# A change to a kernel

A Trainium2 kernel in Tile. Each change is traced through the code before it is run; then its result is given, and at the end why.

## The inputs

From the reference program:

~~~python
D_MODEL = 2048
BATCH = 1
SEQ = 512
DEPTH = 1
DEC_BATCH = 8
DEC_SEQ = 16
PAST_LEN = 512
CHUNK = 64
Q_BLOCK = 128
FOX_HEADS = 8
FOX_HEAD_DIM = 128
FOX_WIDTH = FOX_HEADS * FOX_HEAD_DIM
GDN_HEADS = 8
GDN_DK = 128
GDN_DV = 128
GDN_KEY_WIDTH = GDN_HEADS * GDN_DK
GDN_VAL_WIDTH = GDN_HEADS * GDN_DV
GDN_CONV_CH = 2 * GDN_KEY_WIDTH + GDN_VAL_WIDTH
CONV_W = 4
PLE_DIM = 256
LN_EPS = 1e-5
RMS_EPS = 1e-6
FOX_SCALE = FOX_HEAD_DIM ** -0.5
GDN_SCALE = GDN_DK ** -0.5
DEEPNORM_ALPHA = (2 * DEPTH) ** 0.25
DEEPNORM_BETA = (8 * DEPTH) ** -0.25
SEGMENTS = (FOX_WIDTH, FOX_WIDTH, FOX_WIDTH, FOX_HEADS, FOX_WIDTH,
            GDN_CONV_CH, GDN_HEADS, GDN_HEADS, GDN_VAL_WIDTH,
            D_MODEL, D_MODEL)
SPLIT_IDX = tuple(int(i) for i in np.cumsum(SEGMENTS)[:-1])
N_IN = int(sum(SEGMENTS))
kernel_name = 'fox_gdn_parallel_streaming_encoder'
~~~

The reference program's inputs, by name, type and shape:

~~~text
x_prompt: float32 [1, 512, 2048]
x_sample: float32 [8, 16, 2048]
cache_fox_k: float32 [1, 8, 512, 8, 128]
cache_fox_v: float32 [1, 8, 512, 8, 128]
cache_fox_logf: float32 [1, 8, 512, 8]
state_gdn_conv: float32 [1, 8, 3, 3072]
state_gdn: float32 [1, 8, 8, 128, 128]
p_prompt: float32 [1, 1, 512, 256]
p_sample: float32 [1, 8, 16, 256]
w_in: float32 [1, 2048, 12312]
fox_f_bias: float32 [1, 8]
gdn_conv_w: float32 [1, 4, 3072]
gdn_a_log: float32 [1, 8]
gdn_dt_bias: float32 [1, 8]
gdn_norm_w: float32 [1, 128]
w_out_fox: float32 [1, 1024, 2048]
w_out_gdn: float32 [1, 1024, 2048]
w_out: float32 [1, 2048, 2048]
ln_g: float32 [1, 2048]
ln_b: float32 [1, 2048]
w_pl_proj: float32 [1, 256, 2048]
w_pl_gate: float32 [1, 2048, 2048]
pl_norm_w: float32 [1, 2048]
~~~

## The kernel

This version passes the check below. Parts that the changes do not touch are left out, as marked.

~~~python
from collections import deque
from contextlib import ExitStack
import numpy as np
import concourse.bass as bass
import concourse.tile as tile
from concourse import mybir
F32 = mybir.dt.float32
F32R = mybir.dt.float32r
BF16 = mybir.dt.bfloat16
I32 = mybir.dt.int32
AF = mybir.ActivationFunctionType
ALU = mybir.AluOpType
AX = mybir.AxisListType
P = 128
DM = 2048
T = 640
NPT = 512
HALF = 320
# ... lines 19 to 27 left out
RMS_EPS = 1e-6
# ... lines 29 to 38 left out
class Kernel:
# ... lines 40 to 53 left out
        self.lanes, self.every = [], 2
        self.banks, self.read, self.nbanks = [], {}, 3
        self.now = 0
# ... lines 57 to 87 left out
    def lane(self, dry=False):
        q = {"gens": deque(), "wake": 0, "t": 0.0, "dry": dry}
        self.lanes.append(q)
        return q
    def tick(self):
        self.now += 1
        for q in self.lanes:
            if q["gens"] and q["wake"] <= self.now and q["t"] <= self.clock and (
                    q["dry"] or not self.paced or (self.now % self.every == 0 and self.banks_free())):
                self.step(q)
    def step(self, q):
        while q["gens"]:
            try:
                n, q["t"] = self.watch(q["gens"][0])
                q["wake"] = self.now + n
                return
            except StopIteration:
                q["gens"].popleft()
    def until(self, cond):
        while not cond():
            self.clock += 0.88
            self.tick()
    def par(self, *gens):
        live = [[g, 0, 0.0] for g in gens]
        while live:
            for e in list(live):
                if e[1] <= self.now and e[2] <= self.clock:
                    try:
                        n, e[2] = self.watch(e[0])
                        e[1] = self.now + n
# ... lines 118 to 131 left out
    def zt(self, shape, tag, bufs=1, name=None):
        return self.zp.tile(shape, F32, tag=tag, name=name or tag, bufs=bufs)
    def rsqrt(self, x, n, name, t=None, y=None):
# ... lines 135 to 140 left out
        for _ in range(3):
# ... lines 142 to 145 left out
    def plan(self):
# ... lines 147 to 149 left out
        self.wsums, self.later = {}, [*self.short, *range(n - 32, n - 16, 2), *range(n - 16 + self.GATES, n, 2)]
        while c < n:
            if c in self.short:
                for x in ("S2", "b"):
                    self.wsums[c, x] = self.tc.dram_tile([P, 1024], F32, name=f"ws{c}{x}")
# ... lines 155 to 160 left out
            if c in self.later:
                for x in ("S1", "S2", "b", "S3"):
                    self.wsums[c, x] = self.tc.dram_tile([P, 1024], F32, name=f"ws{c}{x}")
                for i, key in enumerate(((c, 0), (c, "S2"), (c, 1), (c, "b"), (c, "S1"), (c + 1, 1), (c, "S3"))):
                    self.halves.append((*key, "wr", 2))
                    self.ops += [("p", key, p, ((c, i), p)) for p in range(2)]
                c += 2
                continue
            if self.PAIR0 <= c < self.PAIR0 + self.PAIRS * 2:
                self.halves += [(c, 0, "wr", 4), (c + 1, 0, "wr", 4), (c + 1, 1, "sr", 3), (c, 1, "wr", 3)]
                o = [("p", (c, 0), 0),
                     ("s", (c, "S1"), (c + 1, 0), (c + 1, 1), ALU.add),
                     ("s", (c, "S2"), (c, "S1"), (c, 0), ALU.subtract),
                     ("p", (c, "S2"), 1),
                     ("s", (c + 1, 0), (c, 0), (c + 1, 0), ALU.subtract),
                     ("p", (c, 1), 2),
                     ("s", (c, "S2"), (c, 1), (c, "S2"), ALU.subtract),
# ... lines 178 to 185 left out
            cs = range(c, c + (2 if c == 0 else 1))
            for p in range(4):
                for x in cs:
                    if p % 2 == 0:
                        self.halves.append((x, p // 2, "wr", 2))
                    self.ops.append(("p", (x, p // 2), p % 2, (x, p)))
            c += len(cs)
# ... lines 193 to 198 stand in the diff
    def w_tile(self):
        c, hf, tag, uses = self.halves[self.nh]
        self.nh += 1
        self.raw[c, hf] = [self.w_new(tag), uses, tag]
        return c, hf
    def w_dma(self, half, lo=0, hi=1024):
        c, hf = half
        src = self.wsums[half] if half in self.wsums else self.i["w"][2 * c + hf]
        self.nc.sync.dma_start(out=self.raw[half][0][:, lo:hi], in_=src[:, lo:hi])
    def w_load(self):
        self.w_dma(self.w_tile())
    def weight_sums(self, tiles, pairs, waits):
        nc = self.nc
        q = tiles[0].shape[-1]
        if len(waits) > 3:
            yield waits[3]
        for c in self.later[pairs]:
            w, short = self.i["w"], c in self.short
            size = 512 if short else 1024
            for p in range(0, size, q):
                sl = slice(p, min(p + q, size))
                up = slice(sl.start + 512, sl.stop + 512)
                b, d, a, e = (t[:, 0:sl.stop - p] for t in tiles)
                src = [w[2 * c + 1][:, sl], w[2 * c + 1][:, up], w[2 * c][:, sl], w[2 * c][:, up]] if short else \
                    [w[2 * c + 2 + i % 2 - i // 2 * 2][:, sl] for i in range(4)]
                for t, x in zip((b, d, a, e), src):
                    nc.sync.dma_start(out=t, in_=x)
                yield waits[0]
                for n, (o, x, y, op) in enumerate(((d, b, d, ALU.add), (b, a, b, ALU.subtract), (a, d, a, ALU.subtract),
                                                   (e, e, a, ALU.subtract))):
                    nc.gpsimd.tensor_tensor(out=o, in0=x, in1=y, op=op)
                    if n == 1:
                        yield 1
                yield waits[1]
                for x, t in (("S1", d), ("b", b), ("S2", a), ("S3", e)):
                    o = {"S1": "S2", "S3": "b"}.get(x, x) if short else x
                    nc.sync.dma_start(out=self.wsums[c, o][:, sl if o == x else up], in_=t)
                yield waits[2]
    def w_free(self, tag):
        return sum(v[1] > 0 for v in self.raw.values() if v[2] == tag) < 3
    def w_use(self, key):
        e = self.raw[key]
        e[1] -= 1
        if e[1] == 0 and self.now >= 16:
            self.rest = self.now + self.LATE
        return e[0]
    def w_sum(self, key, a, b, op):
        x, y = self.w_use(a), self.w_use(b)
        if key not in (a, b):
            self.raw[key] = [self.w_new("sr"), 3 if key[1] == "S1" else 5, "sr"]
        self.nc.vector.tensor_tensor(out=self.raw[key][0], in0=x, in1=y, op=op)
    def w_piece(self):
        nc = self.nc
        _, key, p, to = self.ops[self.no]
        self.no += 1
        self.np += 1
        src = self.w_use(key)[:, p * 512:p * 512 + 512]
# ... lines 256 to 264 stand in the diff
            return
        o = self.ops[self.no]
        if o[0] == "s":
            if o[2] in self.raw and o[3] in self.raw and (o[1] in self.raw or self.w_free("sr")):
                self.no += 1
                self.w_sum(*o[1:])
# ... lines 271 to 276 stand in the diff
    def split(self, src):
        nc = self.nc
        hi = self.xp.tile([P, T + 2], F32R, tag="xh", name="xh", bufs=KT)[:, 0:T]
        lo = self.xp.tile([P, T + 2], F32R, tag="xl", name="xl", bufs=KT)[:, 0:T]
        nc.scalar.copy(out=hi, in_=src)
        nc.vector.tensor_tensor(out=lo, in0=src, in1=hi.bitcast(F32), op=ALU.subtract)
        return hi, lo
    def split_scaled(self, src, g, pair):
        nc = self.nc
        hi = self.xp.tile([P, T + 2], F32R, tag="xh", name="xh", bufs=KT)
        lo = self.xp.tile([P, T + 2], F32R, tag="xl", name="xl", bufs=KT)
        nc.gpsimd.tensor_copy(out=hi[:, 0:2], in_=pair)
        nc.gpsimd.tensor_tensor(out=lo[:, 0:2], in0=pair, in1=hi[:, 0:2].bitcast(F32), op=ALU.subtract)
        nc.scalar.mul(hi[:, 2:], src, g)
        nc.vector.scalar_tensor_tensor(out=lo[:, 2:], in0=src, scalar=g, in1=hi[:, 2:].bitcast(F32), op0=ALU.mult,
                                       op1=ALU.subtract)
# ... lines 293 to 304 left out
    def column(self, cols=1, each=None, groups=((0, 16),), after=None, base=None, done=None):
# ... lines 306 to 308 left out
        for n0, n1 in groups:
            ps = [tuple(self.gps(x.stop - x.start) for x in self.cut) for _ in range(cols)]
# ... lines 311 to 325 left out
    def wide(self, banks, fin, after=None):
# ... lines 327 to 329 left out
        for s in range(16):
# ... lines 331 to 333 left out
            for t, ps in enumerate(banks):
                if t:
                    self.w_ahead()
                sl = slice(t * P, (t + 1) * P)
# ... lines 338 to 346 left out
    def pair(self, xf, fin, each=None, uv=None, half=False):
# ... lines 348 to 350 left out
        u, v = uv or (self.zt([P, HALF], "u"), self.zt([P, HALF], "v"))
        banks = {}
        def run(i, form, bank, more=False):
# ... lines 354 to 357 left out
            for k in range(last + 1):
# ... lines 359 to 361 left out
                if half and ((c, i), 0) not in self.wq:
                    self.until(lambda: (self.w_ahead(), ((c, i), 0) in self.wq)[1])
                wh, wl = self.wq[(c, i), k // 4]
                w = slice((k % 4) * P, (k % 4) * P + P)
# ... lines 366 to 424 left out
        for hf in range(2):
# ... lines 426 to 555 left out
    def fox_dec(self, h, q, k):
# ... lines 557 to 568 left out
        xd = self.zt([P, T], "xd")
# ... lines 570 to 589 left out
        nc.tensor.transpose(pt[:, 0:P], xd[:, NPT:T], self.ident)
# ... lines 591 to 593 left out
        while self.qkdone[0] < h:
# ... lines 595 to 607 left out
        self.on = self.zt([P, P], "sq", 1, "on")
# ... lines 609 to 614 left out
    def fox_out(self, h, sg, og):
# ... lines 616 to 618 left out
        nc.vector.tensor_tensor(out=og[:, NPT:T], in0=pt[:, 0:P], in1=sg[:, NPT:T], op=ALU.mult)
        nc.sync.dma_start(out=self.ogd[h], in_=og)
        self.outdone = h
        yield 2
    def fox_pro(self, h, q, k, qp, kp, sg):
# ... lines 624 to 627 left out
        def scores(i):
# ... lines 629 to 632 left out
            else:
                self.mm3(s[:, 0:w], [x[:, (i - 1) * P:i * P] for x in qp], kp, slice(0, w), True, True)
            xs = self.zt([P, NPT], "xs", 2)
            nc.vector.scalar_tensor_tensor(out=xs[:, 0:w], in0=nb[:, 0:w], scalar=self.colT[:, i, h:h + 1],
                                           in1=s[:, 0:w], op0=ALU.subtract, op1=ALU.add)
            nc.vector.tensor_tensor(out=xs[:, i * P:w], in0=xs[:, i * P:w], in1=self.cb[:, C_MP:C_MP + P], op=ALU.add)
            return xs
        xs, pT, og = [scores(0)], None, None
        def output(i):
# ... lines 642 to 646 left out
            sl = slice(i * P, (i + 1) * P)
            nc.vector.tensor_tensor(out=og[:, sl], in0=ops[:, 0:P], in1=sg[:, sl], op=ALU.mult)
# ... lines 649 to 656 left out
        def rest():
# ... lines 658 to 662 left out
            self.ends["gens"].append(self.fox_out(h, sg, og))
        for i in range(4):
            if i:
                if i == 2:
                    while self.outdone < h - 1:
                        yield 2
                    og = self.zt([P, T], "og")
# ... lines 670 to 676 left out
            yield from self.softmax(xs[i], P * (i + 1))
            yield 2
        self.chunks["gens"].append(rest())
    def scale_e(self, re):
        nc = self.nc
        tags, e = [("kt", 3), ("vr", 3), ("lt", 2), ("qk", 3)], {}
        def load(n):
            e[n] = self.zt([P, T], *tags[n % 4], "es")
            nc.sync.dma_start(out=e[n], in_=self.ed[n])
# ... lines 686 to 693 stand in the diff
            nc.vector.scalar_tensor_tensor(out=e[n], in0=e[n], scalar=self.plw[:, n:n + 1], in1=re, op0=ALU.mult,
                                           op1=ALU.mult)
            yield 2
            nc.sync.dma_start(out=self.es[n], in_=e[n])
        yield 2
        self.scaled = True
# ... lines 700 to 711 stand in the diff
        nc.gpsimd.tensor_copy(out=self.tails[:, ct, 0:3], in_=strip[:, NPT:NPT + 3])
        nc.gpsimd.tensor_copy(
            out=self.tails[:, ct, 3:27].rearrange("p (b r) -> p b r", r=3),
            in_=strip[:, NPT + 3:SW].rearrange("p (b r) -> p b r", r=19)[:, :, 16:19])
        y = self.zt([P, SW], "cy")
        nc.scalar.mul(y[:, 0:CV], strip[:, 0:CV], tp[:, 4 * ct:4 * ct + 1])
        yield -1
        for i in range(1, 4):
            nc.vector.scalar_tensor_tensor(out=y[:, 0:CV], in0=strip[:, i:i + CV],
                                           scalar=tp[:, 4 * ct + i:4 * ct + i + 1], in1=y[:, 0:CV],
# ... lines 722 to 727 left out
        while self.done[c] < h - (2, 1, 3)[c]:
# ... lines 729 to 737 left out
    def gdn(self, h, kq, v):
        nc, cb = self.nc, self.cb
        while not self.scaled or self.chdone < h - 3 or min(self.ready) < h:
# ... lines 741 to 744 left out
        kt = self.zt([P, 5, P], "kt", 3)
        vr = self.zt([P, 5, P], "vr", 3)
        pk, pd = self.sps(), self.sps()
        for t in range(4):
            nc.tensor.transpose(pk[:, t * P:(t + 1) * P], kq[:, 0, t * P:(t + 1) * P], self.ident)
        nc.tensor.transpose(pd[:, 0:P], kq[:, 0, NPT:T], self.ident)
        nc.tensor.transpose(pd[:, P:2 * P], v[:, NPT:T], self.ident)
        nc.tensor.transpose(pd[:, 2 * P:3 * P], kq[:, 1, NPT:T], self.ident)
        nc.scalar.copy(out=kt[:, 0:4, :], in_=pk.rearrange("p (a b) -> p a b", b=P))
        nc.scalar.copy(out=kt[:, 4, :], in_=pd[:, 0:P])
        nc.scalar.copy(out=vr[:, 4, :], in_=pd[:, P:2 * P])
# ... lines 756 to 759 left out
        for x, p in ((v, pv), (kq[:, 1, :], pq)):
# ... lines 761 to 763 left out
        nc.scalar.copy(out=vr[:, 0:4, :], in_=pv.rearrange("p (a b) -> p a b", b=P))
# ... lines 765 to 769 left out
        for t in range(5):
            nc.scalar.activation(junk, kt[:, t, :], AF.Square, accum_out=ss[:, t:t + 1])
        dt = self.zt([P, 5, P], "dt")
        for t in range(5):
            m = C_DP if t < 4 else C_DD
            nc.vector.scalar_tensor_tensor(out=dt[:, t, :], in0=gr[:, t * P:(t + 1) * P],
                                           scalar=self.colT[:, t, 8 + h:9 + h], in1=cb[:, m:m + P],
                                           op0=ALU.subtract, op1=ALU.add)
# ... lines 778 to 781 left out
        nc.vector.tensor_single_scalar(ss, ss, RMS_EPS, op=ALU.add)
        r = self.rsqrt(ss, 10, "rr")
        cs = self.zt([P, 5, 5], "cs", 4)
        rk = r[:, 0:5]
        nc.vector.tensor_tensor(out=cs[:, 3, :], in0=rk, in1=self.gtl[:, :, h], op=ALU.mult)
        nc.vector.tensor_tensor(out=cs[:, 0, :], in0=ss[:, 0:5], in1=rk, op=ALU.mult)
        nc.vector.tensor_tensor(out=cs[:, 2, :], in0=rk, in1=self.ecol[:, :, 8 + h], op=ALU.mult)
        nc.vector.tensor_tensor(out=cs[:, 1, :], in0=cs[:, 2, :], in1=rk, op=ALU.mult)
        nc.vector.tensor_single_scalar(cs[:, 4, :], r[:, 5:10], GDN_SCALE, op=ALU.mult)
        yield 2
        for t in range(5):
            nc.scalar.mul(kt[:, t, :], kt[:, t, :], cs[:, 3, t:t + 1])
        for t in range(5):
            nc.scalar.mul(vr[:, t, :], vr[:, t, :], cs[:, 0, t:t + 1])
        yield 2
        while self.merged < h - 2:
            yield
        lt = self.zt([P, 5, P], "lt", 2)
        qk = self.zt([P, 5, P], "qk", 3)
        for t0 in (0, 2, 4):
            pp = self.sps()
            for t in range(t0, min(t0 + 2, 5)):
                o = (t - t0) * 256
                x = slice(t * P, (t + 1) * P)
                nc.tensor.matmul(pp[:, o:o + 256].rearrange("p (a b) -> p a b", a=2), kq[:, 0, x], kq[:, :, x],
                                 start=True, stop=True)
            yield 2
            for t in range(t0, min(t0 + 2, 5)):
                o = (t - t0) * 256
                nc.vector.scalar_tensor_tensor(out=lt[:, t, :], in0=pp[:, o:o + P], scalar=cs[:, 1, t:t + 1],
                                               in1=dt[:, t, :], op0=ALU.mult, op1=ALU.mult)
                nc.vector.scalar_tensor_tensor(out=qk[:, t, :], in0=pp[:, o + P:o + 256], scalar=rk[:, t:t + 1],
                                               in1=dt[:, t, :], op0=ALU.mult, op1=ALU.mult)
            yield (2 if t0 < 4 else 1)
        nc.vector.tensor_tensor(out=gr, in0=gr, in1=kq[:, 1, :], op=ALU.mult)
        self.done[0] = h
        self.blocks["gens"].append(self.gdn_blocks(h, kq, lt, qk, gr, kt, vr, cs))
    def gdn_blocks(self, h, kq, lt, qk, qg, kt, vr, cs):
        nc = self.nc
        for a in range(4):
# ... lines 822 to 850 stand in the diff
        st = self.zt([P, 8, P], "st")
        nc.sync.dma_start(out=st, in_=self.i["st"][h])
        for src, pad in ((kq[:, 0, NPT:T], self.kpad), (qg[:, NPT:T], self.gpad)):
            for par in range(2):
                nc.gpsimd.tensor_copy(
                    out=pad.rearrange("p (j two) c -> p j two c", two=2)[:, :, par, 16 * par:16 * par + 16],
                    in_=src.rearrange("p (j two c) -> p j two c", two=2, c=16)[:, :, par, :])
        dd = [slice(32 * a, 32 * a + 32) for a in range(4)]
        for a in range(4):
            nc.gpsimd.tensor_copy(out=uu[dd[a], :, dd[a]], in_=u0[dd[a], :, :])
        yield from self.par(self.gdn_pro(h, kq, lt, qk, qg, kt, vr, cs, u0),
                            self.gdn_dec(h, qk, kt, vr, cs, st))
        self.chdone = h
        self.ends["gens"].append(self.gdn_out(h, self.ob, cs))
    def gdn_out(self, h, ob, cs):
        nc = self.nc
        sg = self.zt([P, T], "og")
# ... lines 868 to 870 left out
        for t in range(5):
            nc.scalar.activation(junk, ob[:, t, :], AF.Square, accum_out=ms[:, t:t + 1])
        yield 2
        rqs = cs[:, 4, :]
        nc.vector.tensor_tensor(out=ms, in0=ms, in1=rqs, op=ALU.mult)
        nc.vector.tensor_tensor(out=ms, in0=ms, in1=rqs, op=ALU.mult)
        nc.vector.tensor_scalar(out=ms, in0=ms, scalar1=1.0 / P, scalar2=RMS_EPS, op0=ALU.mult, op1=ALU.add)
# ... lines 878 to 880 left out
        for t in range(5):
            nc.scalar.mul(ob[:, t, :], ob[:, t, :], f[:, t:t + 1])
        yield (10 if h < 7 else 3)
        og = sg
        po = self.sps()
        for t in range(4):
            nc.tensor.transpose(po[:, t * P:(t + 1) * P], ob[:, t, :], self.ident)
        nc.vector.scalar_tensor_tensor(out=og[:, 0:NPT], in0=po, scalar=self.nw, in1=sg[:, 0:NPT],
                                       op0=ALU.mult, op1=ALU.mult)
        po = self.sps()
        nc.tensor.transpose(po[:, 0:P], ob[:, 4, :], self.ident)
        nc.vector.scalar_tensor_tensor(out=og[:, NPT:T], in0=po[:, 0:P], scalar=self.nw, in1=sg[:, NPT:T],
                                       op0=ALU.mult, op1=ALU.mult)
        yield 2
        if h < 7:
            nc.sync.dma_start(out=self.ogd[8 + h], in_=og)
        else:
            self.last = og
        self.gdone = h
# ... lines 900 to 906 stand in the diff
            for j in range(4):
                nc.tensor.matmul(pd[32 * j:32 * j + 32, 0:P], self.kpad[:, 2 * j + par, :], st[:, 2 * j + par, :],
                                 start=(par == 0), stop=(par == 1))
        rp = self.zt([P, P], "sq", 4, "rp")
        nc.vector.scalar_tensor_tensor(out=rp, in0=pd[:, 0:P], scalar=self.negc[:, 4, h:h + 1], in1=vr[:, 4, :],
# ... lines 912 to 916 left out
        nc.scalar.mul(vn, pd[:, 0:P], cs[:, 2, 4:5])
        vm = self.zt([P, 2, P], "vm")
        nc.gpsimd.tensor_tensor(out=vm, in0=vn[:, None, :].to_broadcast([P, 2, P]),
                                in1=cb[:, C_EO:C_EO + 2, None].to_broadcast([P, 2, P]), op=ALU.mult)
        yield 2
        pd = self.sps()
        for par in range(2):
            for j in range(4):
                nc.tensor.matmul(pd[32 * j:32 * j + 32, 0:P], self.gpad[:, 2 * j + par, :], st[:, 2 * j + par, :],
                                 start=(par == 0), stop=False, skip_group_check=True)
        nc.tensor.matmul(pd[:, 0:P], qk[:, 4, :], vn, start=False, stop=True, skip_group_check=True)
        nc.scalar.copy(out=ob[:, 4, :], in_=pd[:, 0:P])
        yield 2
        for j0 in (0, 2):
            pd = [self.sps(), self.sps()]
            for j, p in zip((j0, j0 + 1), pd):
                g = slice(32 * j, 32 * j + 32)
                nc.tensor.matmul(p[:, 0:2 * P].rearrange("p (a b) -> p a b", b=P), kt[g, 4, :], vm[g],
                                 start=True, stop=True)
            for j, p in zip((j0, j0 + 1), pd):
                for e in range(2):
                    n = 2 * j + e
                    nc.vector.scalar_tensor_tensor(out=st[:, n, :], in0=st[:, n, :], scalar=self.glb[:, h, n:n + 1],
                                                   in1=p[:, e * P:(e + 1) * P], op0=ALU.mult, op1=ALU.add)
            yield 3
        nc.sync.dma_start(out=self.o["sts"][h], in_=st)
    def gdn_pro(self, h, kq, lt, qk, qg, kt, vr, cs, u0):
        nc, uu = self.nc, self.uu
        m0 = self.zt([P, 4, 32], "m0")
        nc.vector.transpose(out=m0, in_=u0[:, 0:4, :])
# ... lines 947 to 951 left out
        for t in range(4):
            for a in (0, 64):
                nc.tensor.matmul(px[a + 32:a + 64, 32 * t:32 * t + 32], lt[a:a + 32, t, a + 32:a + 64],
# ... lines 955 to 960 left out
        for t in range(4):
            nc.tensor.matmul(px[32:64, 32 * t:32 * t + 32], u0[32:64, t, :], xx[32:64, t, :], start=True, stop=True)
# ... lines 963 to 965 left out
        for t in range(4):
            for a in (0, 64):
                nc.tensor.matmul(pu[a:a + 32, 32 * t:32 * t + 32], xx[a + 32:a + 64, t, :], u0[a + 32:a + 64, t, :],
# ... lines 969 to 974 left out
        for t in range(4):
            nc.tensor.matmul(px[64:128, t * 64:(t + 1) * 64], lt[0:64, t, 64:128], t1[:, t, :], start=True, stop=True)
        self.merged = h
# ... lines 978 to 987 left out
        for t in range(4):
            tl = slice(t * P, (t + 1) * P)
            if s is None:
                rp = vr[:, t, :]
            else:
                pd = self.sps()
                nc.tensor.matmul(pd[:, 0:P], kq[:, 0, tl], s, start=True, stop=True)
# ... lines 995 to 997 left out
                nc.vector.scalar_tensor_tensor(out=rp, in0=pd[:, 0:P], scalar=self.negc[:, t, h:h + 1],
                                               in1=vr[:, t, :], op0=ALU.mult, op1=ALU.add)
# ... lines 1000 to 1003 left out
            nc.scalar.mul(vn, pd[:, 0:P], cs[:, 2, t:t + 1])
            yield 2
            pd = self.sps()
            nc.tensor.matmul(pd[:, 0:P], kt[:, t, :], vn, start=True, stop=True)
# ... lines 1008 to 1014 left out
            if s is not None:
                nc.tensor.matmul(po[:, 0:P], qg[:, tl], s, start=True, stop=False)
            nc.tensor.matmul(po[:, 0:P], qk[:, t, :], vn, start=(s is None), stop=True)
            nc.scalar.copy(out=self.ob[:, t, :], in_=po[:, 0:P])
# ... lines 1019 to 1024 left out
    def run(self, ctx):
# ... lines 1026 to 1030 left out
        self.wp = ctx.enter_context(tc.tile_pool(name="wp", bufs=2))
        self.ps = ctx.enter_context(tc.tile_pool(name="ps", bufs=4, space=bass.MemoryType.PSUM))
        dr = tc.dram_tile
        self.ogd = [dr([P, T], F32, name=f"ogd{i}") for i in range(16)]
# ... lines 1035 to 1041 stand in the diff
        self.sgf = [dr([P, T], F32, name=f"sgf{i}") for i in range(2 * H)]
        self.sgd = self.sgf[H:]
        self.qkd = {(h, i): dr([P, T], F32, name=f"qkd{h}{i}") for h in (0, *self.APART) for i in range(2)}
        self.vd = dr([5, P, 1024], F32, name="vd")
        self.kc, self.vc, self.bias = {}, {}, {}
        self.plan()
        self.col = 0
        self.op = [None] * KT
# ... lines 1050 to 1056 stand in the diff
                with tc.tile_pool(name="zs", bufs=1) as self.zp:
                    self.front(work)
                with tc.tile_pool(name="zf", bufs=1) as self.zp:
                    self.phase_fox(work)
            with tc.tile_pool(name="ps2g", bufs=4, space=bass.MemoryType.PSUM) as self.ps2, \
                    tc.tile_pool(name="cs2", bufs=1) as c2, tc.tile_pool(name="zg", bufs=1) as self.zp:
                self.cvst = c2.tile([P, 24, 24], F32, name="cvst")
                nc.sync.dma_start(out=self.cvst, in_=self.i["conv"])
# ... lines 1065 to 1067 left out
            with tc.tile_pool(name="ps2b", bufs=4, space=bass.MemoryType.PSUM) as self.ps2, \
                    tc.tile_pool(name="zb", bufs=1) as self.zp:
                self.tail()
    def values(self, g, temp, after=None):
# ... lines 1072 to 1080 left out
        self.wide([self.gps(512) for _ in range(4)] + [self.dps()],
                  fin, after)
    def front(self, work):
# ... lines 1084 to 1102 left out
        for _ in range(WARM):
# ... lines 1104 to 1110 left out
        small = [self.sps(), self.sps()]
        def each(s):
# ... lines 1113 to 1116 left out
            if s == 9:
                self.consts2()
                work["gens"].append(self.sfx())
        def after(s):
            if s + 2 < KT:
                self.op[s + 2] = self.split(raws[s + 2])
            if s % 4 == 3:
                for hf in range(2):
                    for j in range(4):
                        kk = s - 3 + j
                        nc.tensor.matmul(small[hf][32 * j:32 * j + 32, 0:HALF], wsm[:, kk, :],
# ... lines 1128 to 1130 left out
        for c, x in enumerate(self.spare):
            for hf in range(2):
                sl = slice(hf * HALF, (hf + 1) * HALF)
                if c == 0:
                    nc.scalar.mul(x[:, sl], pre[c][hf], FOX_SCALE)
# ... lines 1136 to 1141 left out
        work["gens"].append(self.rows(small))
        xa, xb = slice(0, HALF), slice(HALF, T)
        xf = {n: [] for n in ("X11", "X21", "X22", "T1", "T2", "T3", "T4")}
        def parts(src, hi, lo):
            nc.scalar.copy(out=hi, in_=src)
            nc.vector.tensor_tensor(out=lo, in0=src, in1=hi.bitcast(F32), op=ALU.subtract)
        def sums(k):
# ... lines 1149 to 1151 left out
            for out, x, y, op in ((b[:, xb], b[:, xb], a[:, xb], ALU.subtract), (a[:, xb], a[:, xb], a[:, xa], ALU.subtract),
                                  (a[:, xa], b[:, xb], a[:, xa], ALU.add), (b[:, xa], b[:, xa], a[:, xa], ALU.subtract)):
# ... lines 1154 to 1170 left out
        self.values(0, temp, lambda s: sums(s // 2) if s % 2 == 0 else None)
        th, late, soon = self.spare[0], deque(), deque()
        def gates(x, hf, z, u=None):
# ... lines 1174 to 1178 left out
            def close(n=self.ng + x):
                self.until(lambda: not work["gens"])
# ... lines 1181 to 1187 left out
        def vals(x, hf, z, u=None):
# ... lines 1189 to 1206 left out
        def merges(x, hf, z, u=None):
# ... lines 1208 to 1219 left out
        def heads(x, hf, z, u=None):
# ... lines 1221 to 1225 left out
            else:
                nc.scalar.mul(o, z, FOX_SCALE)
            def close(h=self.APART[n - self.NG - 2 - self.FRONT // 2]):
                if x == 0:
                    nc.scalar.mul(o, o, FOX_SCALE)
# ... lines 1231 to 1233 left out
            if u is not None:
                late.append(close)
        self.ng = 0
        def weights():
# ... lines 1238 to 1244 stand in the diff
            tiles = []
            def back(i, k):
                if (i, k) in ((0, 4), (1, 0)):
                    q = late if i else soon
                    while q:
                        q.popleft()()
# ... lines 1251 to 1267 left out
        while late:
            late.popleft()()
        self.until(lambda: not self.sums["gens"])
    def phase_fox(self, work):
# ... lines 1272 to 1276 left out
        self.foxdone = self.outdone = self.decdone = -1
        self.qkdone = [-1, -1]
        def head(h, *a):
            yield from self.fox(h, *a)
# ... lines 1281 to 1287 stand in the diff
            if h in self.BETWEEN:
                self.mcol("eacc")
            for c in range(2):
                stored = (h, c) in self.qkd
                if not stored:
                    acc = self.column()[0]
                self.until(lambda: min(self.qkdone) >= h - 2)
                x = self.zt([P, T], "qk"[c], 2)
                qk.append(x)
# ... lines 1297 to 1299 left out
                for hf in range(2):
                    sl = slice(hf * HALF, (hf + 1) * HALF)
                    if c == 0:
                        nc.scalar.mul(x[:, sl], acc[hf], FOX_SCALE)
# ... lines 1304 to 1307 left out
            work["gens"].append(head(h, *qk))
        for _ in range(2 - len(self.BETWEEN)):
# ... lines 1310 to 1314 left out
        def after(s):
            if s in (12, 14):
                hi = self.zp.tile([P, T], F32R, tag=("q", "sg")[s // 14], name="ph", bufs=2)
                lo = self.zp.tile([P, T], F32R, tag=("k", "vn")[s // 14], name="pl", bufs=2)
                src = pr[(s - 12) // 2]
                nc.scalar.copy(out=hi, in_=src)
                nc.vector.tensor_tensor(out=lo, in0=src, in1=hi.bitcast(F32), op=ALU.subtract)
# ... lines 1322 to 1325 left out
        self.until(lambda: not self.sums["gens"])
# ... lines 1327 to 1331 left out
        for hf in range(2):
            nc.scalar.activation(m[:, hf * HALF:(hf + 1) * HALF], acc[hf], AF.Tanh, scale=0.5)
        nc.sync.dma_start(out=self.md[self.nm], in_=m)
        self.nm += 1
    def phase_gdn(self, conv, work):
# ... lines 1337 to 1346 stand in the diff
        self.kpad = self.zt([P, 8, 32], "kpad")
        self.gpad = self.zt([P, 8, 32], "gpad")
        for x in (self.uu, self.t1[0:64], self.kpad, self.gpad):
            nc.gpsimd.memset(x, 0.0)
# ... lines 1351 to 1360 stand in the diff
                if c == 1:
                    v = self.zt([P, T], "v")
                self.until(lambda: self.untapped == 0)
                ct = 8 * (0, 2, 1)[c] + h
                self.untapped += 1
                stp = self.strip_evac(acc, ct)
                conv["gens"].append(self.conv_silu(stp, ct, h, c, v if c == 1 else kq[:, 1 - c // 2, :]))
            if h == 7:
                self.every = 1
            work["gens"].append(self.gdn(h, kq, v))
            for _ in range(self.FILL[h] if h < 7 else self.FILL[7] - 2):
                self.mcol("sg")
        raw, nop = {}, [None] * KT
        due, order = deque(), (0, 2, 4, 6, 1, 3, 5, 7)
        def load(k, tag, to=raw):
            to[k] = self.zt([P, {"ws": 684, "lanes": 1024}.get(tag, T)], tag, 3 if tag in ("kt", "vr", "qk", "gr") else 2 if tag == "lt" else 1,
                            "ogr")[:, 0:T]
            nc.sync.dma_start(out=to[k], in_=self.ogd[k])
        def load1(i):
            load(order[i], ("strip", "cy", "sg")[i % 3])
            due.append((self.now + 8, i))
        def each1(s):
            if s == 8:
                self.until(lambda: not conv["gens"])
# ... lines 1385 to 1387 left out
        def take():
            i = due.popleft()[1]
# ... lines 1390 to 1392 left out
        def after(s):
            if due and due[0][0] <= self.now and due[0][1] <= s:
                take()
            if s == 8:
                conv["gens"].append(forms())
        xa, xb = slice(0, HALF), slice(HALF, T)
# ... lines 1399 to 1402 left out
        def form_sums(k, step):
            a, b = fr[2 * k], fr[2 * k + 1]
            for o, x, y, op in ((b[:, xb], b[:, xb], a[:, xb], ALU.subtract), (a[:, xb], a[:, xb], a[:, xa], ALU.subtract),
                                (a[:, xa], b[:, xb], a[:, xa], ALU.add), (b[:, xa], b[:, xa], a[:, xa], ALU.subtract)):
                nc.vector.tensor_tensor(out=o, in0=x, in1=y, op=op)
            yield step
        def form_splits(k, step):
# ... lines 1410 to 1414 left out
            for t, sl in ((t1, xb), (t2, xa)):
                nc.scalar.copy(out=t[:, xa], in_=a[:, sl])
                nc.vector.tensor_tensor(out=t[:, xb], in0=a[:, sl], in1=t[:, xa].bitcast(F32), op=ALU.subtract)
# ... lines 1418 to 1424 left out
        def forms():
            while self.sums["gens"]:
                yield 1
            load2(0, "ws")
            while self.done[0] < 7:
# ... lines 1430 to 1433 left out
            yield from form_sums(0, 3)
            while self.op is not nop or due:
                yield 1
            load2(3, "sg")
            yield from form_splits(0, 3)
            load2(4, "ws")
            load2(5, "dt")
            yield from form_sums(1, 3)
            yield from form_splits(1, 3)
            load2(6, "v")
            load2(7, "sg")
            for k in (2, 3):
                yield from form_sums(k, self.FREE)
                yield from form_splits(k, self.FREE)
# ... lines 1448 to 1457 left out
            self.nf += 1
        for n in range(self.PLAIN):
            def each(s):
                while n == 0 and due and (due[0][0] <= self.now or order[due[0][1]] <= s):
# ... lines 1462 to 1468 stand in the diff
                return
            if x == 0 and hf == 0:
                fx[0] = self.zt([P, T], "strip", 1, "fx")
# ... lines 1472 to 1477 left out
        def store():
            while late:
                i, t = late.popleft()
                nc.sync.dma_start(out=self.fd[i], in_=t)
        again = dict(zip(range(8, 15), ("dt", "v", "kt", "vr", "lt", "qk", "gr")))
        for n in range(self.PLAIN, 8):
            def each(i, k):
                if (i, k) == (1, 3):
                    store()
                if n in (5, 6) and k == 0 and i in (2, 3, 4, 5):
                    x = 4 * n - 14 + i
                    if x < 15:
                        self.until(lambda: self.gdone >= x - 8)
# ... lines 1491 to 1498 left out
            self.pair(xf, kept2, each, uv=(uv, fx[1][:, xb]), half=True)
            self.nf += 2
        store()
        self.until(lambda: self.gdone == 7)
        nop[15] = self.split(self.last)
        self.until(lambda: self.gdone == 7 and not self.sums["gens"])
# ... lines 1505 to 1513 left out
    def e_evac(self, n, ps):
        nc = self.nc
        if n == 0:
            self.until(lambda: self.decdone == 7 and not self.sums["gens"])
            self.eacc = self.zt([P, T], "eacc")
            tiles = [self.zt([P, 1024], *x, "e")[:, 0:T] for x in (("kc", 4), ("kc", 4), ("ws", 1), *[("vc", 4)] * 4)]
# ... lines 1520 to 1532 left out
    def rstd(self, acc1, acc2, eps, out, new, free, mean=None):
        nc = self.nc
        a, b = slice(0, HALF), slice(HALF, T)
        w = []
        for acc in (acc1, acc2):
            if acc is None:
                continue
            pp = self.sps()
            for g in range(4):
                nc.tensor.matmul(pp[32 * g:32 * g + 32, 0:160], self.ones[:, 0:32], acc[:, g * 160:(g + 1) * 160],
                                 start=True, stop=True)
            w.append(pp)
        yield 1
        t, ym = new(), new()
        v, m, y = (t[:, 160 * i:160 * i + 160] for i in range(3))
        if acc1 is not None:
            nc.vector.tensor_single_scalar(m, w[0][:, 0:160], 1.0 / DM, op=ALU.mult)
            for sl in (a, b):
                pp = self.sps()
                nc.tensor.matmul(pp[:, 0:HALF], self.ones, acc1[:, sl], start=True, stop=True)
                nc.scalar.mul(mean[:, sl], pp[:, 0:HALF], -1.0 / DM)
            nc.vector.tensor_tensor(out=m, in0=m, in1=m, op=ALU.mult)
            nc.vector.tensor_single_scalar(m, m, eps, op=ALU.subtract)
            nc.vector.scalar_tensor_tensor(out=v, in0=w[1][:, 0:160], scalar=1.0 / DM, in1=m, op0=ALU.mult,
                                           op1=ALU.subtract)
        else:
            nc.vector.tensor_scalar(out=v, in0=w[0][:, 0:160], scalar1=1.0 / DM, scalar2=eps, op0=ALU.mult,
                                    op1=ALU.add)
        self.rsqrt(v, 160, "rq", m, y)
        yf = ym
        ym = yf.rearrange("p (a b) -> p a b", b=160)
        nc.vector.tensor_tensor(out=ym, in0=y[:, None, :].to_broadcast([P, 4, 160]),
                                in1=self.cb[:, C_G4:C_G4 + 4, None].to_broadcast([P, 4, 160]), op=ALU.mult)
        yield 7
        for sl in (a, b):
            pp = self.sps()
            nc.tensor.matmul(pp[:, 0:HALF], self.ones, yf[:, sl], start=True, stop=True)
            nc.scalar.copy(out=out[:, sl], in_=pp[:, 0:HALF])
        free(t)
        free(yf)
        yield 1
    def tail(self):
# ... lines 1575 to 1577 left out
        slots, where = deque(range(34)), {}
# ... lines 1579 to 1601 left out
        tw, ab, tf, held = {}, {}, {}, {}
# ... lines 1603 to 1679 left out
        uv, acc1, acc2, cmean = new(wide=True), None, None, None
# ... lines 1681 to 1704 left out
        def fin(x, hf, z, p=None):
# ... lines 1706 to 1826 left out
        def sums(k):
# ... lines 1828 to 1842 left out
        def gform(k, name):
            w1, w2 = tw[k]
            t = new(F32R, True)
            if name == "T1":
                src, hi, lo = w2[:, ta], t[:, ta], t[:, tb]
            else:
                src, hi, lo = (w2[:, tb], w1[:, ta])[name == "T4"], t[:, g1], t[:, g2]
# ... lines 1850 to 1859 left out
        def second(k):
            src = t2[k - k % 2][:, (ta, tb)[k % 2]]
# ... lines 1862 to 1900 left out
        def gfin(x, hf, z, u=None):
# ... lines 1902 to 1921 left out
        def mul(n, sl):
            tt(out=th[n][:, sl], in0=th[n][:, sl], in1=rs[:, sl], op=ALU.mult)
# ... lines 1924 to 1989 left out
def _consts():
# ... lines 1991 to 1993 left out
    same = blk[:, None] == blk[None, :]
# ... lines 1995 to 2011 left out
    eye = np.zeros((20, 4, 8, 32), np.float32)
    for c in range(4):
        for j in range(8):
            eye[:, c, j, 8 * c + j] = 1.0
    return cb, smask, eye.reshape(80, 256)
def _layout(a):
# ... lines 2018 to 2031 left out
    m_ = iter(m[nf + 3:])
# ... lines 2033 to 2035 left out
    rest = iter(m[nf:nf + 3])
    for h in range(1, H):
        bl += [next(rest) for _ in range(h in Kernel.BETWEEN)]
# ... lines 2039 to 2044 left out
    for h in range(H):
        bl += [gq[h], gv[h], gk[h]]
        bl += [next(m_) for _ in range(Kernel.FILL[h])]
# ... lines 2048 to 2084 left out
    cb, smask, eye = _consts()
    arr = {"w": w, "xT": x.T.reshape(KT, P, T), "pT": pp.T.reshape(2, P, T),
           "wsm": wsm.reshape(KT, P, 32).transpose(1, 0, 2), "kc": kc, "vc": vc, "lfr": lfr, "conv": conv,
           "st": a["state_gdn"][0].transpose(1, 2, 0, 3), "cvec": cvec, "rowb": rowb, "cb": cb, "smask": smask,
           "eye": eye}
    return {n: np.ascontiguousarray(v, dtype=f) for n, v in arr.items()}
_OUTS = {"y": (KT, P, T), "fk": (H, P, T), "fv": (5, P, 1024), "logf": (H, T), "conv": (P, 24, 27),
         "stp": (H, P, P), "sts": (H, P, 8, P)}
def kernel(**inputs):
# ... lines 2094 to 2100 stand in the diff
        Kernel(tc, ins, outs).run(ctx)
    res = _run(nc, [{f"in_{n}": v for n, v in arr.items()}], core_ids=[0]).results[0]
    g = {n: np.asarray(res[f"out_{n}"]) for n in _OUTS}
    y = g["y"].reshape(DM, T).T
# ... lines 2105 to 2119 left out
~~~

## The check

Each version is built for the chip and then run in the instruction-level simulator with its race detector on. The run must end, and the outputs must be finite and agree with the reference within bounds. A version can fail by a data race, a semaphore race, a deadlock, NaN or inf, wrong values, a read of memory that it has not written, or a refusal by the build. The simulator fills memory that was never written with NaN and refuses most reads of bytes that still belong to an earlier tile. Tile gives a tile its slot at its first write; tiles of one tag take their slots in the order in which the code first writes them, while other ready work may be reordered; a deadlock over slots is found when the kernel is built.

## Change 1, to the kernel above

~~~diff
--- before.py
+++ after.py
@@ -193,6 +193,8 @@
         self.raw, self.wq, self.used = {}, {}, 0
         self.rest = 0
         self.nh = self.no = self.np = 0
+        self.summed, self.adds = False, deque()
+        self.SUMMED = n - 48
     def w_new(self, tag):
         pool = self.wp if tag == "wr" else self.zp
         return pool.tile([P, 1024], F32, tag=tag, name=tag, bufs=3)
@@ -256,9 +258,19 @@
         hi = self.wp.tile([P, 512], F32R, tag="wh", name="wh", bufs=self.PIECES)
         lo = self.wp.tile([P, 512], F32R, tag="wl", name="wl", bufs=self.PIECES)
         nc.scalar.copy(out=hi, in_=src)
-        nc.vector.tensor_tensor(out=lo, in0=src, in1=hi.bitcast(F32), op=ALU.subtract)
+        c, hf = key
+        if self.summed and key not in self.wsums and c < self.SUMMED:
+            nc.scalar.mul(lo, src, -1.0)
+            self.adds.append((self.now + 4, to, lo, self.i["w"][2 * c + hf][:, p * 512:p * 512 + 512]))
+        else:
+            nc.vector.tensor_tensor(out=lo, in0=src, in1=hi.bitcast(F32), op=ALU.subtract)
         self.wq[to] = (hi, lo)
+    def w_adds(self, key=None):
+        while self.adds and (self.adds[0][0] <= self.now or any(x[1] == key for x in self.adds)):
+            _, _, lo, src = self.adds.popleft()
+            self.nc.gpsimd.dma_start(out=lo, in_=src, accum_op=ALU.add)
     def w_ahead(self):
+        self.w_adds()
         if self.nh < len(self.halves) and self.now >= self.rest and self.w_free(self.halves[self.nh][2]):
             self.w_load()
         if self.no == len(self.ops):
@@ -271,6 +283,7 @@
         elif self.np - self.used < self.PIECES and o[1] in self.raw:
             self.w_piece()
     def wk(self, c, k):
+        self.w_adds((c, k // 4))
         hi, lo = self.wq[c, k // 4]
         s = slice((k % 4) * P, (k % 4) * P + P)
         return hi[:, s], lo[:, s]
@@ -686,8 +699,8 @@
         yield 12
         for n in range(4):
             load(n)
-        small = iter(("og", "ob"))
-        yield from self.rstd(None, re, RMS_EPS, re, lambda: self.zt([P, T], next(small), 1, "rt"), lambda t: None)
+        small = iter((("og", 1), ("ob", 2)))
+        yield from self.rstd(None, re, RMS_EPS, re, lambda: self.zt([P, T], *next(small), "rt"), lambda t: None)
         for n in range(16):
             if n + 4 < 16:
                 load(n + 4)
@@ -700,12 +713,12 @@
     def strip_evac(self, ps, ct):
         nc = self.nc
         st = self.zt([P, SW], "strip")
-        nc.gpsimd.memset(st[:, 0:3], 0.0)
+        nc.vector.memset(st[:, 0:3], 0.0)
         nc.scalar.copy(out=st[:, 3:3 + HALF], in_=ps[0])
         nc.scalar.copy(out=st[:, 3 + HALF:3 + NPT], in_=ps[1][:, 0:NPT - HALF])
         sv = st[:, NPT + 3:SW].rearrange("p (b r) -> p b r", r=19)
         nc.scalar.copy(out=sv[:, :, 3:19], in_=ps[1][:, NPT - HALF:HALF].rearrange("p (b r) -> p b r", r=16))
-        nc.gpsimd.tensor_copy(out=sv[:, :, 0:3], in_=self.cvst[:, ct, :].rearrange("p (b r) -> p b r", r=3))
+        nc.vector.tensor_copy(out=sv[:, :, 0:3], in_=self.cvst[:, ct, :].rearrange("p (b r) -> p b r", r=3))
         return st
     def conv_silu(self, strip, ct, h, c, dst):
         nc, tp = self.nc, self.taps
@@ -822,29 +835,35 @@
             sl = slice(32 * a, 32 * a + 32)
             nc.sync.dma_start(out=self.ld[:, a].rearrange("t j i -> j t i"), in_=lt[sl, :, sl])
         yield 5
+        x = self.zt([80, 8, 32], "sx")
+        nc.sync.dma_start(out=x.rearrange("p c i -> p (c i)"), in_=self.i["eye"])
         lanes = self.zt([80, 32, 32], "lanes")
         nc.sync.dma_start(out=lanes.rearrange("p j i -> p (j i)"),
                           in_=bass.AP(self.ld.tensor, self.ld.offset, [[1024, 20], [0, 4], [1, 1024]]))
         yield 5
-        x = self.zt([80, 8, 32], "sx")
         tmp = self.zt([80, 8, 32], "sx2")
         for j in range(31):
             n = 31 - j
-            xo = self.eye if j == 0 else x
-            nc.gpsimd.tensor_tensor(out=tmp[:, :, 0:n], in0=xo[:, :, j:j + 1].to_broadcast([80, 8, n]),
+            nc.vector.tensor_tensor(out=tmp[:, :, 0:n], in0=x[:, :, j:j + 1].to_broadcast([80, 8, n]),
                                     in1=lanes[:, j:j + 1, j + 1:32].to_broadcast([80, 8, n]), op=ALU.mult)
-            nc.gpsimd.tensor_tensor(out=x[:, :, j + 1:32], in0=xo[:, :, j + 1:32], in1=tmp[:, :, 0:n], op=ALU.subtract)
-            if j == 0:
-                nc.gpsimd.tensor_copy(out=x[:, :, 0:1], in_=self.eye[:, :, 0:1])
+            nc.vector.tensor_tensor(out=x[:, :, j + 1:32], in0=x[:, :, j + 1:32], in1=tmp[:, :, 0:n], op=ALU.subtract)
             if j % 2 == 1:
                 yield -1
-        nc.sync.dma_start(out=self.xd, in_=x.rearrange("p c i -> p (c i)"))
+        self.inv = h
+        while self.fed < h - 2:
+            yield
+        nc.sync.dma_start(out=self.xd[h % 2], in_=x.rearrange("p c i -> p (c i)"))
+        self.feeds["gens"].append(self.gdn_feed(h, kq, lt, qk, qg, kt, vr, cs))
+    def gdn_feed(self, h, kq, lt, qk, qg, kt, vr, cs):
+        nc = self.nc
         yield 5
         while self.chdone < h - 2:
             yield 2
         u0 = self.zt([P, 5, 32], "u0", 2)
-        nc.sync.dma_start(out=u0, in_=bass.AP(self.xd.tensor, self.xd.offset, [[32, P], [4096, 5], [1, 32]]))
-        yield 4
+        xd = self.xd[h % 2]
+        nc.sync.dma_start(out=u0, in_=bass.AP(xd.tensor, xd.offset, [[32, P], [4096, 5], [1, 32]]))
+        self.fed = h
+        yield 7
         self.chunks["gens"].append(self.gdn_chunks(h, kq, lt, qk, qg, kt, vr, cs, u0))
     def gdn_chunks(self, h, kq, lt, qk, qg, kt, vr, cs, u0):
         nc, uu = self.nc, self.uu
@@ -900,7 +919,7 @@
         yield
     def gdn_dec(self, h, qk, kt, vr, cs, st):
         nc, cb = self.nc, self.cb
-        self.ob = ob = self.zt([P, 5, P], "ob")
+        self.ob = ob = self.zt([P, 5, P], "ob", 2)
         yield 9
         pd = self.sps()
         for par in range(2):
@@ -1035,7 +1054,7 @@
         self.md = [dr([P, T], F32, name=f"md{i}") for i in range(32)]
         self.ed = [dr([P, T], F32, name=f"ed{i}") for i in range(16)]
         self.ld = dr([5, 4, 32, 32], F32, name="ld")
-        self.xd = dr([80, 256], F32, name="xd")
+        self.xd = [dr([80, 256], F32, name=f"xd{i}") for i in range(2)]
         self.sqd = dr([P, T], F32, name="sqd")
         self.es = [dr([P, T], F32, name=f"es{i}") for i in range(16)]
         self.rr = [dr([P, T], F32, name=f"rr{i}") for i in range(16)]
@@ -1050,7 +1069,7 @@
         self.cut = slice(0, HALF), slice(HALF, T)
         self.nm = 0
         work, conv, self.ends = self.lane(), self.lane(True), self.lane()
-        self.blocks, self.chunks, self.sums = self.lane(True), self.lane(), self.lane(True)
+        self.blocks, self.feeds, self.chunks, self.sums = self.lane(True), self.lane(True), self.lane(), self.lane(True)
         self.work = work
         with tc.manual_schedule():
             with tc.tile_pool(name="ps2f", bufs=3, space=bass.MemoryType.PSUM) as self.ps2:
@@ -1238,7 +1257,7 @@
             while work["gens"]:
                 yield 1
             ws = self.zt([P, T], "nb", 1, "ws"), self.spare[1]
-            yield from self.weight_sums([t[:, x:x + 256] for t in ws for x in (0, 256)], slice(0, 12), (6, 4, 2))
+            yield from self.weight_sums([t[:, x:x + 256] for t in ws for x in (0, 256)], slice(0, 11), (6, 4, 2))
         self.sums["gens"].append(weights())
         for n in range(self.PAIRS):
             last = n == self.PAIRS - 1
@@ -1281,7 +1300,7 @@
             self.foxdone = h
         self.vn = {}
         ws = self.zt([P, 1024], "ws")
-        self.sums["gens"].append(self.weight_sums([ws[:, x:x + 256] for x in range(0, 1024, 256)], slice(12, 14),
+        self.sums["gens"].append(self.weight_sums([ws[:, x:x + 256] for x in range(0, 1024, 256)], slice(11, 13),
                                                   (9, 7, 5, 20)))
         for h in range(H):
             qk = []
@@ -1337,10 +1356,8 @@
         nc = self.nc
         re = self.zt([P, T], "dt", 1, "re")
         nc.sync.dma_start(out=re, in_=self.sqd)
-        self.eye = self.zt([80, 8, 32], "eye")
-        nc.sync.dma_start(out=self.eye.rearrange("p c i -> p (c i)"), in_=self.i["eye"])
         ws = self.zt([P, 684], "ws")
-        self.sums["gens"].append(self.weight_sums([ws[:, x:x + 171] for x in range(0, 684, 171)], slice(14, None),
+        self.sums["gens"].append(self.weight_sums([ws[:, x:x + 171] for x in range(0, 684, 171)], slice(13, None),
                                                   (8, 6, 4)))
         self.uu = self.zt([P, 5, P], "uu")
         self.t1 = self.zt([P, 4, 64], "t1")
@@ -1351,10 +1368,11 @@
         kqs = self.zt([P, 5, T], "kqs")
         self.ready, self.done = [-1] * 3, [-1] * 3
         self.gdone = -1
-        self.scaled, self.chdone, self.merged = False, -1, -1
+        self.scaled, self.chdone, self.merged, self.fed, self.inv = False, -1, -1, -1, -1
         self.ends["gens"].append(self.scale_e(re))
         self.untapped = 0
         for h in range(H):
+            self.summed = h > 0
             for c in range(3):
                 acc = self.column()[0]
                 kq = kqs[:, h % 3:4 + h % 2:3 + h % 2 - h % 3]
@@ -1462,7 +1480,8 @@
                     take()
             self.column(groups=((0, 8), (8, 16)), base=0, each=each, done=kept)
         self.until(lambda: len(xf["X11"]) == 4)
-        uv = self.zt([P, HALF], "gth", 1, "u")
+        self.until(lambda: self.inv == 7)
+        uv = self.zt([P, 1024], "lanes", 1, "u")[:, 0:HALF]
         fx, late = {}, deque()
         def kept2(x, hf, z, u=None):
             if (x, hf) == (1, 1):
@@ -2094,7 +2113,7 @@
     import concourse.bacc as _bacc
     from concourse.bass_utils import run_bass_kernel_spmd as _run
     arr = _layout({k: np.asarray(v) for k, v in inputs.items()})
-    nc = _bacc.Bacc("TRN2", target_bir_lowering=False, num_devices=1, dynamic_dma_scratch_size=1024)
+    nc = _bacc.Bacc("TRN2", target_bir_lowering=False, num_devices=1, dynamic_dma_scratch_size=2048)
     ins = {n: nc.dram_tensor(f"in_{n}", v.shape, F32, kind="ExternalInput").ap() for n, v in arr.items()}
     outs = {n: nc.dram_tensor(f"out_{n}", s, F32, kind="ExternalOutput").ap() for n, s in _OUTS.items()}
     with tile.TileContext(nc) as tc, ExitStack() as ctx:
~~~

### Trace

1. Hunks in order.
- `plan`: adds `summed`, queue `adds`, `SUMMED = n - 48`.
- `w_piece`, `w_adds`, `w_ahead`, `wk`: on a new branch `lo` (tag `wl`, F32R, [P,512]) is written by `nc.scalar.mul(lo, src, -1.0)`, later by a GpSimd accumulating DMA from `self.i["w"]`.
- `scale_e` and `gdn_dec`: tag `ob` gets 2 bufs.
- `strip_evac`: memset and copy move from GpSimd to VectorE.
- `gdn_blocks`: `x` (tag `sx`) is loaded from `eye` by DMA; the solve moves to VectorE; `self.inv`, `self.fed`; store to `xd[h % 2]`; new `gdn_feed`.
- `run`: two DRAM tiles `xd`, new lane `feeds`.
- Three `weight_sums` slices: (0,11), (11,13), (13,None).
- `phase_gdn`: tile `eye` removed; `summed = h > 0`; `uv` moves from tag `gth` to `lanes` after `inv == 7`.
- `dynamic_dma_scratch_size` 1024 to 2048.

2. Is the value of `lo` right on the new branch? `hi` is `src` rounded to F32R by `nc.scalar.copy`. `nc.scalar.mul(lo, src, -1.0)` writes −src through the same engine into the same dtype, so −round(src) = −hi under a sign-symmetric rounding. The DMA then adds the weight, giving src − hi, the old result. `w_dma` loads `raw[c, hf]` from `self.i["w"][2 * c + hf]` when the key is not in `wsums`, and the piece is `[:, p*512:p*512+512]`; the DMA source is the same slice. For p = 0 it is columns 0:512, for p = 1 columns 512:1024. The arithmetic holds.

3. Can the branch meet a key whose SBUF data differs from DRAM, or with a string `hf`? The PAIR keys `(c,"S2")` and the in-place `("s", (c + 1, 0), ...)` are consumed in `front`, where `summed` is False. `short` columns: `(c,"S2")` and `(c,"b")` sit in `wsums` and take the old branch; their numeric keys are raw weights. `later` columns start at n−32 or are in `short`, and c < n−48 excludes the tail ones. The `short` ops are left out (lines 155 to 160). From the printed lines, only raw keys reach the branch.

4. Is the DMA legal? It is issued from `nc.gpsimd`. The Trainium skill, "DMA: Bandwidth & Descriptors", states that accumulate and cast are SWDGE only, and that a float32r destination always casts. So this is accumulate together with cast, on the one queue allowed each. Whether the two may be combined, the Trainium skill does not say. The page warns that an accumulating DMA beside another access of the same bytes loses writes unless ordered; Tile draws the edge from `scalar.mul` to the DMA as both name `lo`. A transfer of 128 partitions × 2 KiB needs at least 128 descriptor pairs, each descriptor 16 B; the diff doubles the scratch alongside. Legality stays open on the combination.

5. Is the add traced before every matmul that reads `lo`? `wk` calls `self.w_adds((c, k // 4))`; the loop pops until no entry has `x[1] == key`, and `to` for plain columns is `(x, p)`, the key of `wq`. With entries (c,0), (c,1) queued and key (c,1), both are popped. `pair` reads `self.wq[(c, i), k // 4]` directly, without `wk`. Only numeric keys with c < n−48 could reach it unflushed. The `half=True` calls run after the h loop. `mcol` and `wide` bodies are left out. In `pair` the piece was prefetched up to PIECES ahead and `w_ahead` flushes after 4 ticks. No printed line shows an unflushed read; the risk is wrong values, possible only.

6. Slot reuse of `wl`: a new `lo` is made only when `np - used < PIECES`, so the earlier tile in that slot has had its matmuls traced, and hence its add. The add always precedes the reads, so no late write lands on a released tile.

7. The solve. Before: j = 0 read `eye`, wrote `x[:, :, 1:32]` and copied column 0. Now `x` holds `eye` from the DMA, [80,256] to [80, 8·32]. j = 0: n = 31, tmp = x[:,:,0]·lanes[0,1:32], x[:,:,1:32] −= tmp. j = 15: n = 16, columns 16:32. j = 30: n = 1, column 31. Column 0 stays the eye. All inputs start at partition 0, so no quadrant hang. `self.eye` has no remaining printed reader. Equivalent.

8. `sx` has one buf. The eye load of head h+1 follows, in the same `blocks` lane, the store `xd[h % 2]` of head h, both on sync, and Tile waits on the release. The store precedes the load in trace, so no cycle.

9. `xd` ring and flags. h = 0: fed = −1 ≥ −2, store xd[0]. h = 1: −1 ≥ −1, store xd[1]. h = 2 waits fed ≥ 0, which is set after the read of xd[0] is traced. h = 7 waits fed ≥ 5, the last reader of xd[1]. `u0` (2 bufs) still waits `chdone >= h - 2`. The AP reaches 127·32 + 4·4096 + 31 = 20479 < 80·256. A bare `yield` is already handled by `watch` in `gdn` (`while self.merged < h - 2: yield`). Feed h needs chdone ≥ h−2, which needs only earlier feeds. The chain progresses.

10. `ob` with 2 bufs: both allocation sites agree. `rstd` tile `ym` takes one slot, head 0 the other, head 1 returns to the first. `gdn_pro` writes `self.ob` after `gdn_dec` has set it only if pro yields first, as before; timing unchanged inside `par`. With feeds now ahead, chunks h+1 can start while `gdn_out(h)` still reads `ob`, and the second slot covers that; `gdn_out` holds its own `ob` argument. Chunks h+2 against `gdn_out(h)` on the `ends` lane has no printed flag, a slot deadlock that is possible if `ends` lags two heads.

11. `uv` on `lanes`, one buf, 4096 B, same size as [80,32,32] F32. `inv == 7` is set after the last read of `lanes`. `again` has no `lanes`; `load` has a `lanes` size entry, which no printed caller uses. A later load on that tag while `uv` lives would deadlock; printed loads use `ws`, `sg`, `dt`, `v`, `strip`, `cy`.

12. Space in `zg`: `ob` +2560 B, `eye` −1024 B, scratch +1024 B, `gth` −1280 B. Net near +1.25 KiB; the total cannot be formed from printed lines.

13. `weight_sums` slices 0:11, 11:13, 13: still cover every entry once. Entry 11 and 13 are produced one phase later; `phase_fox` ends on `not self.sums["gens"]`, and entries after `short` serve columns ≥ n−32, used after `forms` waits on `sums`. `strip_evac` on VectorE touches SBUF only and is legal.

14. Weighing. No printed line gives a certain fault. Possible ones, by when met: build refusal of accumulate with cast into F32R or of space; a slot deadlock on `ob` or `lanes`; wrong values from an unflushed add in `pair`. The riskiest access is the accumulating DMA into `lo`, closed for ordering by `self.w_adds((c, k // 4))` in `wk`. The forecast is a pass, with modest confidence.

Verdict before the run: it passes the check (chance of passing: 57 in 100).

### Result

The version passed the check. It also gave the right result on a Trainium2 chip.

## Why change 1 passed

A near version deadlocked:

~~~text
DeadlockException: Deadlock detected!
Tile ob_18480 (needed by I-18742, InstTensorCopy from kernel.py::945) is waiting for a slot of tag 'ob' (without tag= or offset=, a tile's tag is its name) of pool 'zg' (bufs=1); all of that tag's slots are held by ob_17644.
If the tiles on a line above must be live at the same time, raise bufs= for their tag or give some of them another tag.
  line 2118, in kernel: with tile.TileContext(nc) as tc, ExitStack() as ctx:
~~~

From that version to this one (the hunks that bear on the fault; 5 others are left out):

~~~diff
--- before.py
+++ after.py
@@ -700,6 +700,6 @@
         for n in range(4):
             load(n)
-        small = iter(("og", "ob"))
-        yield from self.rstd(None, re, RMS_EPS, re, lambda: self.zt([P, T], next(small), 1, "rt"), lambda t: None)
+        small = iter((("og", 1), ("ob", 2)))
+        yield from self.rstd(None, re, RMS_EPS, re, lambda: self.zt([P, T], *next(small), "rt"), lambda t: None)
         for n in range(16):
             if n + 4 < 16:
@@ -918,5 +920,5 @@
     def gdn_dec(self, h, qk, kt, vr, cs, st):
         nc, cb = self.nc, self.cb
-        self.ob = ob = self.zt([P, 5, P], "ob")
+        self.ob = ob = self.zt([P, 5, P], "ob", 2)
         yield 9
         pd = self.sps()
~~~

The tightest place is tag `ob`. The change moves the `u0` load to the `feeds` lane, so the next solve no longer stands behind it, and the next head's `gdn_chunks` is likelier to be queued already when `self.chdone = h` is set and `gdn_out(h)` has only just been appended to `ends`. No printed flag makes `gdn_dec` wait for `gdn_out`.

The rule comes from the message: a tile cannot be first written while all slots of its tag are held. With one slot, `ob_18480` waits for `ob_17644`. The position given for I-18742 matches `nc.scalar.copy(out=ob[:, 4, :], in_=pd[:, 0:P])`. The holder is likely the previous head's `ob`, whose last readers in `gdn_out` (the transposes of `ob[:, t, :]`) likely stand behind that copy, directly or through other engines, under `tc.manual_schedule()`. Under `tc.manual_schedule()` each engine issues its instructions in the order written, which would close the cycle.

`self.zt([P, 5, P], "ob", 2)` and the matching `("ob", 2)` in `scale_e` give the next head its own slot, at 2560 B more per partition. The kernel before the change passed with one slot. No printed wait protected it there; likely only pacing did, since one lane ran the solve, the store and the `u0` load in series. One slot with the other new lines: not run.

The trace in hindsight. Step 10 decided it: "the second slot covers that" names the overlap on which the near version deadlocked. Step 14 ranked the accumulating DMA as riskiest instead.

The result settles, for this schedule: accumulate with cast into F32R (step 4; it built and was right on the chip), an unflushed add read in `pair` (step 5), a two-head lag on `ob` (step 10), a later load on `lanes` (step 11) and space (step 12). None of them caused a fault.

Steps 3, 5, 6, 11 and 12 rested on left-out lines; step 2 assumed sign-symmetric rounding.

To carry over. When a change lets the next head's producer stage start earlier, check each single-slot tag it writes: it is safe if the previous head's last readers are traced before the new tile's first write; otherwise it can deadlock under `tc.manual_schedule()`, and raising `bufs` at every allocation site of that tag or giving some of the tiles another tag prevents it.
